# A change to a kernel

A Trainium2 kernel in Tile for eight cores. Each change is traced through the code before it is run; then its result is given, and at the end why.

## The inputs

From the reference program:

~~~python
D_MODEL = 1024
BATCH = 1
SEQ = 128
DEPTH = 1
DEC_BATCH = 1
DEC_SEQ = 2048
PAST_LEN = 128
GRID_W = 64
EPS = 1e-6
A_WIDTH = D_MODEL // 2
A_HEADS = 4
A_DV = A_WIDTH // A_HEADS
A_KWIDTH = A_WIDTH // 2
A_DK = A_KWIDTH // A_HEADS
A_RANK = 16
A_TAU = 16.0
A_CHUNK = 64
B_WIDTH = D_MODEL // 4
B_KSIZE = 31
C_WIDTH = D_MODEL // 4
C_HEADS = 4
C_HEAD_DIM = C_WIDTH // C_HEADS
C_CHUNK = 128
MIX_WIDTH = A_WIDTH + B_WIDTH + C_WIDTH
D_FF = 4 * D_MODEL
N_MOD = 6
IN_SPLITS = (
    A_KWIDTH,
    2 * A_KWIDTH,
    2 * A_KWIDTH + A_WIDTH,
    2 * A_KWIDTH + 2 * A_WIDTH,
    2 * A_KWIDTH + 2 * A_WIDTH + 2 * A_RANK,
    2 * A_KWIDTH + 2 * A_WIDTH + 2 * A_RANK + 2 * B_WIDTH,
)
IN_WIDTH = 2 * A_KWIDTH + 2 * A_WIDTH + 2 * A_RANK + 2 * B_WIDTH + 2 * C_WIDTH
kernel_name = "hybrid_gla_conformer_gmlp_diffusion_step"
_drawn_inputs = setup_float32
def setup_float32(seed: int = 0) -> dict:
    key = jax.random.key(0)
    ks = jax.random.split(key, 32)
    f32 = jnp.float32
    L = DEPTH
    def nrm(k, shape, scale):
        return jax.random.normal(k, shape, f32) * scale
    return {
        "x_prompt": nrm(ks[0], (BATCH, SEQ, D_MODEL), 1.0),
        "x_sample": nrm(ks[1], (DEC_BATCH, DEC_SEQ, D_MODEL), 1.0),
        "c": nrm(ks[2], (DEC_BATCH, D_MODEL), 1.0),
        "state_gla": nrm(ks[3], (DEC_BATCH, DEPTH, 2, A_HEADS, A_DK, A_DV), 1.0),
        "c_ctx": nrm(ks[4], (D_MODEL,), 1.0),
        "w_mod": nrm(ks[5], (L, D_MODEL, N_MOD * D_MODEL), 0.5 * D_MODEL ** -0.5),
        "b_mod": nrm(ks[6], (L, N_MOD * D_MODEL), 0.05),
        "norm1_g": 1.0 + nrm(ks[7], (L, D_MODEL), 0.05),
        "w_in": nrm(ks[8], (L, D_MODEL, IN_WIDTH), D_MODEL ** -0.5),
        "w_a_gate": nrm(ks[9], (L, 2, A_RANK, A_KWIDTH), A_RANK ** -0.5),
        "b_a_gate": nrm(ks[10], (L, 2, A_KWIDTH), 0.5),
        "a_norm_g": 1.0 + nrm(ks[11], (L, A_DV), 0.05),
        "w_dw": nrm(ks[12], (L, B_KSIZE, 1, B_WIDTH), B_KSIZE ** -0.5),
        "b_ln_g": 1.0 + nrm(ks[13], (L, B_WIDTH), 0.05),
        "b_ln_b": nrm(ks[14], (L, B_WIDTH), 0.05),
        "c_ln_g": 1.0 + nrm(ks[15], (L, C_WIDTH), 0.05),
        "c_ln_b": nrm(ks[16], (L, C_WIDTH), 0.05),
        "w_s": nrm(ks[17], (L, C_HEADS, C_CHUNK, C_CHUNK), C_CHUNK ** -0.5),
        "b_s": 1.0 + nrm(ks[18], (L, C_HEADS, C_CHUNK), 0.1),
        "w_out": nrm(ks[19], (L, MIX_WIDTH, D_MODEL), MIX_WIDTH ** -0.5),
        "norm2_g": 1.0 + nrm(ks[20], (L, D_MODEL), 0.05),
        "w_ff1": nrm(ks[21], (L, D_MODEL, D_FF), D_MODEL ** -0.5),
        "w_ff2": nrm(ks[22], (L, D_FF, D_MODEL), D_FF ** -0.5),
        "final_g": 1.0 + nrm(ks[23], (D_MODEL,), 0.05),
    }
def setup_float32(seed=0):
    import zlib
    import numpy as np
    out = dict(_drawn_inputs(seed))
    spreads = {}
    factors = {'state_gla': 8.0,
     'a_norm_g': 6.779,
     'b_ln_g': 8.0,
     'b_ln_b': 8.0,
     'c_ln_g': 8.0,
     'c_ln_b': 8.0,
     'b_s': 5.139,
     'norm2_g': 4.658}
    for name, (base, spread) in spreads.items():
        noise = np.random.default_rng([zlib.crc32(name.encode()), seed]).standard_normal(out[name].shape)
        drawn = base * np.exp(spread * noise) if base else spread * noise
        out[name] = __import__('jax').numpy.asarray(drawn.astype(out[name].dtype))
    for name, factor in factors.items():
        out[name] = (out[name] * factor).astype(out[name].dtype)
    return out
def setup_inputs():
    return {k: jnp.asarray(v).astype(jnp.bfloat16) for k, v in setup_float32(0).items()}
~~~

## The kernel

This version passes the check below.

~~~python
import concourse.bass as bass
from concourse import mybir
BF = mybir.dt.bfloat16
F32 = mybir.dt.float32
AF = mybir.ActivationFunctionType
ALU = mybir.AluOpType
EPS = 1e-6
ALL = [list(range(8))]
def input_shard_spec():
    return {"x_sample": (None, ("core_a", "core_b", "hbm"), None)}
def kernel(tc, ins, outs):
    nc = tc.nc
    PE, ACT, DVE, POOL, SP = nc.tensor, nc.scalar, nc.vector, nc.gpsimd, nc.sync
    pid = nc.partition_id()
    y_prompt, y_sample, new_state = outs
    W_IN, W_OUT, W_F1 = 0, 41984, 41984 + 16384
    SYNC = mybir.DependencyInfo(mybir.DependencyClass.Sync, mybir.DependencyReason.DATA)
    def after(later, earlier, why):
        tc.add_manual_dep(later.ins, earlier.ins.name, SYNC, reason=why)
    with (
        tc.tile_pool(name="wp", bufs=1) as wp,
        tc.tile_pool(name="keep", bufs=1) as kp,
        tc.psum_pool(name="ps", bufs=8) as pp,
    ):
        def ps(shape, dtype=F32, name="ps"):
            return pp.tile(shape, dtype, name=name, tag="ps")
        def kt(shape, dtype, name):
            return kp.tile(shape, dtype, name=name, tag=name)
        mixer = tc.tile_pool(name="mixer", bufs=1)
        mp = mixer.__enter__()
        def mt(shape, dtype, name, bufs=None, tag=None):
            tag = tag or name
            return mp.tile(shape, dtype, name=name, tag=tag) if bufs is None else mp.tile(
                shape, dtype, name=name, tag=tag, bufs=bufs)
        def rstd(out, in_):
            ACT.activation(out=out, in_=in_, func=AF.Ln, bias=epsc[0:out.shape[0], :])
            ACT.activation(out=out, in_=out, func=AF.Exp, scale=-0.5)
        epsc = kt([128, 1], F32, "epsc")
        POOL.memset(epsc[:], EPS)
        mhalf = kt([128, 1], F32, "mhalf")
        POOL.memset(mhalf[:], -0.5)
        stream = []
        DEPTH = 2
        gate = []
        def load(out, in_):
            d = SP.dma_start(out=out, in_=in_)
            if len(stream) >= DEPTH:
                after(d, stream[-DEPTH], "at most two weight loads in flight")
            elif gate:
                after(d, gate[0], "weights behind the first exchange")
            stream.append(d)
        ENG = mybir.EngineType
        order = tc.manual_schedule(engines={ENG.PE, ENG.Activation, ENG.DVE})
        order.__enter__()
        zt = mt([128, 128], BF, "zt")
        DVE.memset(zt[:], 0.0)
        xs = [mt([128, 1024], BF, f"x{i}") for i in range(3)]
        xo = mt([16, 1024], BF, "xo")
        vst = [mt([72, 128], BF, "vst0"), mt([25, 128], BF, "vst1")]
        wm1 = mt([128, 8, 256], BF, "wm1")
        wm2 = wp.tile([128, 8, 512], BF, name="wm2", offset=W_F1 + 16384)
        wmod = ins["w_mod"][0].rearrange("(k p) n -> p k n", p=128)
        xsrc = ins["x_sample"]
        vkeys = ("c", "c_ctx", "b_mod", "norm1_g", "norm2_g", "final_g", "b_ln_g", "b_ln_b", "a_norm_g", "c_ln_g",
                 "c_ln_b")
        voff, vn_, off = {}, {}, 0
        for key in vkeys:
            voff[key] = off
            n = 1
            for d in ins[key].shape:
                n *= d
            vn_[key] = n // 128
            off += n // 128
        assert off == 97
        def vload(eng, key):
            src = ins[key]
            full = src[:] if len(src.shape) == 1 else src[:].flatten()
            o = voff[key]
            dst = vst[0][o:o + vn_[key], :] if o < 72 else vst[1][o - 72:o - 72 + vn_[key], :]
            eng.dma_start(out=dst, in_=full.rearrange("(r p) -> r p", p=128))
        vload(ACT, "c")
        vload(ACT, "c_ctx")
        nc.scalar.preload_act_table_set("gelu_apprx_tanh_and_others")
        SP.dma_start(out=xs[0][:], in_=xsrc[0, 0:128, :])
        SP.dma_start(out=xs[1][:], in_=xsrc[0, 128:256, :])
        for h in range(2):
            SP.dma_start(out=wm1[:, 4 * h:4 * h + 4, :], in_=wmod[:, 4 * h:4 * h + 4, bass.ds(pid * 256, 256)])
        SP.dma_start(out=xs[2][:], in_=ins["x_prompt"][0])
        for key in vkeys[2:4]:
            vload(SP, key)
        ident = kt([128, 128], BF, "ident")
        POOL.memset(ident[:], 1.0)
        POOL.affine_select(out=ident[:], in_=ident[:], compare_op=ALU.is_equal, fill=0.0, base=0,
                           pattern=[[-1, 128]], channel_multiplier=1)
        def vec(key, i=0, n=1):
            return vT[:, voff[key] + i:voff[key] + i + n]
        warm = ps([128, 128])
        def keep_warm(n):
            for _ in range(n):
                PE.matmul(warm[:], zt[:], zt[:], start=True, stop=True)
        keep_warm(24)
        vT = kt([128, 97], F32, "vT")
        cps = ps([128, 16], BF)
        PE.transpose(cps[:], vst[0][0:16, :], ident[0:16, 0:16])
        cth = mt([128, 16], F32, "cth")
        ACT.activation(out=cth[:], in_=cps[:], func=AF.Tanh, scale=0.5)
        chalf = mt([128, 16], F32, "chalf")
        DVE.tensor_single_scalar(out=chalf[:], in_=cps[:], scalar=0.5, op=ALU.mult)
        scT = mt([128, 2, 8], BF, "scT")
        DVE.scalar_tensor_tensor(out=scT[:].rearrange("p a b -> p (a b)"), in0=cth[:], scalar=1.0, in1=chalf[:],
                                 op0=ALU.add, op1=ALU.mult)
        keep_warm(16)
        def modmm(wm, n):
            mps = ps([2, n])
            for k in range(8):
                PE.matmul(mps[:], scT[:, :, k], wm[:, k, :], start=(k == 0), stop=(k == 7))
            return mps
        def modx(mps, n, name):
            mine = mt([2, n], BF, "mine" + name)
            gate.append(DVE.tensor_copy(out=mine[:], in_=mps[:]))
            every = mt([2, 8, n], BF, "every1", tag="evs") if name == "1" else wp.tile(
                [2, 8, n], BF, name="every2", offset=W_F1 + 16384 + 8192)
            with tc.collective(replica_groups=ALL, shared_outs=[every[:]], sems=1) as cc:
                (recv,) = cc.sems
                inc = cc.remote_dma_broadcast_einops(every[:], mine[:], remote_sem=recv, repeat="R p f -> S p R f")
                cc.wait_inc(recv, inc, acquire=[every[:]])
            return every
        def modT(every, n, base, name):
            nch = 8 * n // 128
            tps = ps([128, nch, 2])
            ev = every[:].rearrange("p r (h c) -> p (r h) c", c=128)
            for i in range(nch):
                PE.matmul(tps[:, i, :], ev[:, i, :], ident[0:2, 0:2], start=True, stop=True)
            t = kt([128, 2, nch], F32, "mod" + name)
            for w in range(2):
                DVE.tensor_tensor(out=t[:, w, :], in0=tps[:, :, w], in1=vec("b_mod", base, nch), op=ALU.add)
            return t
        mps1 = modmm(wm1, 256)
        sss = []
        for i in range(3):
            junk = mt([128, 1024], BF, "junk", bufs=2, tag="lx")
            ss = mt([128, 1], F32, f"ss{i}")
            ACT.activation(out=junk[:], in_=xs[i][:], func=AF.Square, accum_out=ss[:])
            sss.append(ss)
        dg = []
        def diag_rstd(i):
            rs = mt([128, 1], F32, f"rs{i}")
            DVE.tensor_scalar(out=rs[:], in0=sss[i][:], scalar1=1.0 / 1024, scalar2=EPS, op0=ALU.mult, op1=ALU.add)
            POOL.tensor_tensor(out=rs[:], in0=rs[:], in1=mhalf[:], op=ALU.pow)
            d = mt([128, 128], BF, f"dg{i}")
            DVE.tensor_scalar(out=d[:], in0=ident[:], scalar1=rs[:], scalar2=None, op0=ALU.mult)
            dg.append(d)
        diag_rstd(0)
        diag_rstd(1)
        ev1 = modx(mps1, 256, "1")
        diag_rstd(2)
        win = ins["w_in"][0].rearrange("(k p) n -> p k n", p=128)
        groups = {"lr": (1536, 1568), "k": (256, 512), "v": (512, 1024), "q": (0, 256), "glu": (1568, 2080),
                  "uv": (2080, 2592), "g": (1024, 1536)}
        wi = {}
        o = W_IN
        for g, (a, b) in groups.items():
            kk = 8 if b - a <= 256 else 4
            wi[g] = []
            for h in range(8 // kk):
                t = wp.tile([128, kk, b - a], BF, name=f"wi_{g}{h}", offset=o)
                o += kk * (b - a) * 2
                wi[g].append(t)
        def load_win(g):
            a, b = groups[g]
            for h, t in enumerate(wi[g]):
                kk = t.shape[1]
                load(t[:], win[:, h * kk:(h + 1) * kk, a:b])
        def W(g, k, a, b):
            kk = wi[g][0].shape[1]
            return wi[g][k // kk][:, k % kk, a:b]
        load_win("lr")
        load_win("k")
        wg = mt([33, 512], BF, "wg")
        DVE.memset(wg[:], 0.0)
        SP.dma_start(out=wg[0:16, 0:256], in_=ins["w_a_gate"][0, 0])
        SP.dma_start(out=wg[16:32, 256:512], in_=ins["w_a_gate"][0, 1])
        SP.dma_start(out=wg[32:33, :], in_=ins["b_a_gate"][:].flatten().rearrange("(o n) -> o n", o=1))
        load_win("v")
        wdr = mt([8, 8, 4, 32], BF, "wdr")
        DVE.memset(wdr[:], 0.0)
        wds = ins["w_dw"][0].rearrange("t o (g c) -> t (o g) c", c=32)
        for t in range(4):
            n = 8 if t < 3 else 7
            SP.dma_start(out=wdr[0:n, :, t, :], in_=wds[t::4])
        wsr = mt([128, 4, 128], BF, "wsr")
        SP.dma_start(out=wsr[:], in_=ins["w_s"][0].rearrange("h p q -> p h q"))
        bsb = mt([128, 2, 128], BF, "bsb")
        for g in range(2):
            SP.dma_start(out=bsb[g * 64:(g + 1) * 64], in_=ins["b_s"][0].rearrange("(ct g) p -> g ct p", g=2)[g]
                         .partition_broadcast(64))
        for key in vkeys[4:]:
            vload(SP, key)
        SP.dma_start(out=xo[:], in_=ins["x_prompt"][0, bass.ds(pid * 16, 16), :])
        load_win("q")
        load_win("glu")
        load_win("uv")
        for h in range(2):
            load(wm2[:, 4 * h:4 * h + 4, :], wmod[:, 4 * h:4 * h + 4, bass.ds(2048 + pid * 512, 512)])
        load_win("g")
        s0 = mt([128, 4, 128], BF, "s0")
        sg = ins["state_gla"][0, 0].rearrange("z (hp g) d v -> z hp g d v", g=2)
        for z in range(2):
            for hp in range(2):
                SP.dma_start(out=s0[:, z * 2 + hp, :], in_=sg[z, hp].rearrange("g d v -> (g d) v"))
        wo = []
        for q in range(4):
            t = wp.tile([128, 2, 1024], BF, name=f"wo{q}", offset=W_OUT + q * 4096)
            load(t[:], ins["w_out"][0].rearrange("(k p) n -> p k n", p=128)[:, 2 * q:2 * q + 2, :])
            wo.append(t)
        f1 = []
        f1s = ins["w_ff1"][0].rearrange("(k p) n -> p k n", p=128)
        def load_f1(j):
            base = W_F1 + j * 16384 if j < 3 else W_IN
            for q in range(4):
                t = wp.tile([128, 8, 256], BF, name=f"f1_{j}{q}", offset=base + q * 4096)
                c0 = j * 1024 + q * 256
                load(t[:], f1s[:, :, c0:c0 + 256])
                f1.append(t)
        load_f1(0)
        msk = mt([128, 2, 128], BF, "msk")
        POOL.memset(msk[:], 1.0)
        POOL.affine_select(out=msk[:, 0, :], in_=msk[:, 0, :], compare_op=ALU.is_ge, fill=0.0, base=0,
                           pattern=[[1, 128]], channel_multiplier=-1)
        POOL.affine_select(out=msk[:, 1, :], in_=msk[:, 1, :], compare_op=ALU.is_ge, fill=0.0, base=0,
                           pattern=[[-1, 128]], channel_multiplier=1)
        half = mt([128, 2], BF, "half")
        POOL.memset(half[:], 1.0 / 16)
        POOL.affine_select(out=half[:, 0:1], in_=half[:, 0:1], compare_op=ALU.is_ge, fill=0.0, base=63,
                           pattern=[[0, 1]], channel_multiplier=-1)
        POOL.affine_select(out=half[:, 1:2], in_=half[:, 1:2], compare_op=ALU.is_ge, fill=0.0, base=-64,
                           pattern=[[0, 1]], channel_multiplier=1)
        lrT = mt([33, 384], BF, "lrT")
        POOL.memset(lrT[32:33, :], 1.0)
        ones_dv = mt([128, 128], BF, "ones_dv")
        POOL.memset(ones_dv[:], 1.0 / 128)
        ones_c = mt([128, 128], BF, "ones_c")
        POOL.memset(ones_c[:], 1.0 / 256)
        cen_o = mt([128, 128], BF, "cen_o")
        POOL.memset(cen_o[:], -1.0 / 256)
        ones_d = kt([128, 128], BF, "ones_d")
        POOL.memset(ones_d[:], 1.0 / 1024)
        o32 = mt([128, 128], BF, "o32")
        POOL.memset(o32[:], 1.0 / 32)
        one = mt([128, 128], BF, "one")
        POOL.memset(one[:], 1.0)
        xcpad = mt([128, 2, 476], BF, "xcpad")
        POOL.memset(xcpad[:], 0.0)
        xcp = mt([128, 2, 158], BF, "xcp")
        POOL.memset(xcp[:], 0.0)
        sfx = mt([128, 9, 4], F32, "sfx")
        POOL.memset(sfx[:], 1.0)
        cmpt = mt([128, 2, 15], F32, "cmpt")
        POOL.memset(cmpt[:], 0.0)
        POOL.memset(cmpt[:, 0, 0:7], 1.0)
        POOL.memset(cmpt[:, 1, 8:15], 1.0)
        xh = mt([128, 8, 384], BF, "xh")
        for k in range(8):
            hp_ = ps([128, 384])
            for i in range(3):
                PE.matmul(hp_[:, i * 128:(i + 1) * 128], xs[i][:, k * 128:(k + 1) * 128], dg[i][:],
                          start=True, stop=True)
            (DVE.tensor_copy if k % 2 else ACT.copy)(out=xh[:, k, :], in_=hp_[:])
        vps0 = ps([128, 72], BF)
        PE.transpose(vps0[:], vst[0][:], ident[0:72, 0:72])
        DVE.tensor_copy(out=vT[:, 0:72], in_=vps0[:])
        xT = kt([128, 8, 272], BF, "xT")
        def raw(k, copy):
            tp = ps([128, 272], BF)
            PE.transpose(tp[:, 0:16], xo[:, k * 128:(k + 1) * 128], ident[0:16, 0:16])
            for i in range(2):
                PE.transpose(tp[:, 16 + i * 128:16 + (i + 1) * 128], xs[i][:, k * 128:(k + 1) * 128], ident[:])
            copy(out=xT[:, k, :], in_=tp[:])
        m1 = modT(ev1, 256, 0, "1")
        A1 = kt([128, 2, 8], F32, "A1")
        for w in range(2):
            DVE.scalar_tensor_tensor(out=A1[:, w, :], in0=m1[:, w, 8:16], scalar=1.0, in1=vec("norm1_g", 0, 8),
                                     op0=ALU.add, op1=ALU.mult)
        hT = mt([128, 8, 400], BF, "hT")
        for k in range(8):
            DVE.tensor_scalar(out=hT[:, k, 16:272], in0=xh[:, k, 0:256], scalar1=A1[:, 0, k:k + 1],
                              scalar2=m1[:, 0, k:k + 1], op0=ALU.mult, op1=ALU.add)
            if k in (2, 5, 7):
                POOL.tensor_scalar(out=hT[:, k, 272:400], in0=xh[:, k, 256:384], scalar1=A1[:, 1, k:k + 1],
                                   scalar2=m1[:, 1, k:k + 1], op0=ALU.mult, op1=ALU.add)
            else:
                ACT.activation(out=hT[:, k, 272:400], in_=xh[:, k, 256:384], func=AF.Identity,
                               scale=A1[:, 1, k:k + 1], bias=m1[:, 1, k:k + 1])
        half32 = mt([128, 2], F32, "half32")
        DVE.tensor_copy(out=half32[:], in_=half[:])
        tri = mt([128, 2, 128], BF, "tri")
        for z in range(2):
            DVE.tensor_scalar(out=tri[:, z, :], in0=msk[:, z, :], scalar1=1.0 / 16, scalar2=half32[:, z:z + 1],
                              op0=ALU.mult, op1=ALU.subtract)
        def zT(grp, c0, n=128, a=16, b=400):
            p = ps([n, b - a])
            for k in range(8):
                PE.matmul(p[:], W(grp, k, c0, c0 + n), hT[:, k, a:b], start=(k == 0), stop=(k == 7))
            return p
        def zN(grp, c, a, b):
            p = ps([128, b - a])
            for k in range(8):
                PE.matmul(p[:], hT[:, k, 16 + c * 128:16 + (c + 1) * 128], W(grp, k, a, b), start=(k == 0),
                          stop=(k == 7))
            return p
        plr = zT("lr", 0, 32)
        ACT.copy(out=lrT[0:32, :], in_=plr[:])
        nc.scalar.preload_act_table_set("natural_log_exp_and_others")
        pk0 = zT("k", 0)
        kT = mt([128, 2, 384], BF, "kT")
        DVE.tensor_copy(out=kT[:, 0, :], in_=pk0[:])
        lps, la = [], []
        for c in range(3):
            lp = ps([128, 512])
            PE.matmul(lp[:], lrT[:, c * 128:(c + 1) * 128], wg[:], start=True, stop=True)
            lps.append(lp)
        def log_gate(c):
            lx = mt([128, 512], F32, "lx", bufs=2)
            ACT.activation(out=lx[:], in_=lps[c][:], func=AF.Abs)
            ACT.activation(out=lx[:], in_=lx[:], func=AF.Exp, scale=-1.0)
            ACT.activation(out=lx[:], in_=lx[:], func=AF.Ln, bias=1.0)
            t = mt([128, 512], BF, f"la{c}")
            DVE.scalar_tensor_tensor(out=t[:], in0=lps[c][:], scalar=0.0, in1=lx[:], op0=ALU.min, op1=ALU.subtract)
            la.append(t)
        log_gate(0)
        pk1 = zT("k", 128)
        DVE.tensor_copy(out=kT[:, 1, :], in_=pk1[:])
        log_gate(1)
        vN = []
        def vload_(c):
            p = zN("v", c, 0, 512)
            t = mt([128, 512], BF, f"vN{c}")
            DVE.tensor_copy(out=t[:], in_=p[:])
            vN.append(t)
        vload_(0)
        log_gate(2)
        vload_(1)
        et = mt([128, 3, 4, 2], F32, "et")
        tot = [ps([128, 2, 4, 2]), None]
        bps = []
        def cumul(c):
            bp = ps([128, 4, 128])
            for zh in range(4):
                PE.matmul(bp[:, zh, :], la[c][:, zh * 128:(zh + 1) * 128], tri[:, zh // 2, :], start=True, stop=True)
            tp = tot[c // 2][:, c % 2]
            for zh in range(4):
                PE.matmul(tp[:, zh, :], la[c][:, zh * 128:(zh + 1) * 128], half[:], start=True, stop=True)
            bps.append(bp)
        kd = []
        def decayed_k(c):
            e = mt([128, 4, 128], BF, f"en{c}", tag=f"en{c % 2}")
            ACT.activation(out=e[:], in_=bps[c][:], func=AF.Exp, scale=-1.0)
            tk = mt([128, 4, 128], BF, f"kd{c}")
            for z in range(2):
                DVE.tensor_tensor(out=tk[:, 2 * z:2 * z + 2, :], in0=e[:, 2 * z:2 * z + 2, :],
                                  in1=kT[:, :, c * 128:(c + 1) * 128], op=ALU.mult)
            kd.append(tk)
        cumul(0)
        cumul(1)
        ACT.activation(out=et[:, 0:2], in_=tot[0][:], func=AF.Exp)
        es = mt([128, 3, 4], F32, "es")
        for z in range(2):
            zz = slice(2 * z, 2 * z + 2)
            near, far = z, 1 - z
            DVE.tensor_tensor(out=es[:, near, zz], in0=et[:, near, zz, 1 - z], in1=et[:, far, zz, z], op=ALU.mult)
            DVE.tensor_copy(out=es[:, far, zz], in_=et[:, far, zz, 1 - z])
        decayed_k(0)
        decayed_k(1)
        def ends(c):
            ke = mt([128, 4, 128], BF, "ke", bufs=2)
            for zh in range(4):
                DVE.tensor_scalar(out=ke[:, zh, :], in0=kd[c][:, zh, :], scalar1=es[:, c, zh:zh + 1], scalar2=None,
                                  op0=ALU.mult)
            return ke
        def turned(ke, copy):
            kp_ = ps([128, 4, 128], BF)
            for zh in range(4):
                PE.transpose(kp_[:, zh, :], ke[:, zh, :], ident[:])
            kn = mt([128, 4, 128], BF, "kn", bufs=2)
            copy(out=kn[:], in_=kp_[:])
            return kn
        def sums(c, kn):
            kv = ps([128, 4, 128])
            for zh in range(4):
                for g in range(2):
                    h = 2 * (zh % 2) + g
                    PE.matmul(kv[g * 64:g * 64 + 64, zh, :], kn[:, zh, g * 64:g * 64 + 64],
                              vN[c][:, h * 128:(h + 1) * 128], start=True, stop=True)
            return kv
        ke0 = ends(0)
        ke1 = ends(1)
        vload_(2)
        kn0 = turned(ke0, ACT.copy)
        kn1 = turned(ke1, DVE.tensor_copy)
        tot[1] = ps([128, 1, 4, 2])
        cumul(2)
        qT = mt([128, 2, 272], BF, "qT")
        DVE.tensor_copy(out=hT[:, :, 0:16], in_=hT[:, :, bass.ds(272 + pid * 16, 16)])
        D = mt([128, 2, 4], F32, "D")
        for c in range(2):
            DVE.tensor_tensor(out=D[:, c, :], in0=et[:, c, :, 0], in1=et[:, c, :, 1], op=ALU.mult)
        msg = mt([128, 4, 129], BF, "msg")
        DVE.tensor_tensor(out=msg[:, :, 128], in0=D[:, 0, :], in1=D[:, 1, :], op=ALU.mult)
        buf = mt([128, 1536], F32, "buf", tag="xh")
        A0s = buf[:, 0:512].rearrange("p (z v) -> p z v", z=4)
        kvs = (sums(0, kn0), sums(1, kn1))
        for z in range(2):
            near, far = z, 1 - z
            ACT.copy(out=A0s[:, 2 * z:2 * z + 2, :], in_=kvs[near][:, 2 * z:2 * z + 2, :])
            for zh in range(2 * z, 2 * z + 2):
                DVE.scalar_tensor_tensor(out=msg[:, zh, 0:128], in0=A0s[:, zh, :], scalar=et[:, far, zh, 1 - z:2 - z],
                                         in1=kvs[far][:, zh, :], op0=ALU.mult, op1=ALU.add)
        evs = mt([128, 8, 516], BF, "evs")
        with tc.collective(replica_groups=ALL, shared_outs=[evs[:]], sems=1) as cc:
            (recv,) = cc.sems
            inc = cc.remote_dma_broadcast_einops(evs[:], msg[:].rearrange("p a b -> p (a b)"), remote_sem=recv,
                                                 repeat="R p f -> S p R f")
            cc.wait_inc(recv, inc, acquire=[evs[:]])
        mod32 = mt([128, 32], BF, "mod32")
        DVE.tensor_tensor(out=mod32[:], in0=ident[:, 0:32], in1=ident[:, 32:64], op=ALU.add)
        for g in range(2, 4):
            DVE.tensor_tensor(out=mod32[:], in0=mod32[:], in1=ident[:, 32 * g:32 * g + 32], op=ALU.add)
        cwp = ps([128, 8, 8])
        for g in range(8):
            PE.matmul(cwp[:, g, :], wdr[:, g].rearrange("q t c -> q (t c)"), ident[0:8, 0:8], start=True, stop=True)
        cw = mt([128, 8, 8], BF, "cw")
        DVE.tensor_single_scalar(out=cw[:], in_=cwp[:], scalar=0.5, op=ALU.mult)
        dgw = wp.tile([128, 8, 8, 32], BF, name="dgw", offset=W_F1 + 2 * 16384)
        for g in range(8):
            POOL.tensor_tensor(out=dgw[:, g], in0=mod32[:].unsqueeze(1).to_broadcast([128, 8, 32]),
                               in1=cw[:, g].unsqueeze(2).to_broadcast([128, 8, 32]), op=ALU.mult)
        for hp in range(2):
            p = zT("q", hp * 128, 128, 0, 272)
            ACT.mul(out=qT[:, hp, :], in_=p[:], mul=0.125)
        ACT.activation(out=et[:, 2:3], in_=tot[1][:], func=AF.Exp)
        for z in range(2):
            zz = slice(2 * z, 2 * z + 2)
            DVE.tensor_copy(out=es[:, 2, zz], in_=et[:, 2, zz, 1 - z])
        decayed_k(2)
        ke2 = ends(2)
        qd = []
        for c in range(3):
            ep = mt([128, 4, 128], BF, "ep", bufs=2)
            ACT.activation(out=ep[:], in_=bps[c][:], func=AF.Exp)
            n = 16 if c == 2 else 128
            q0 = 0 if c == 2 else 16 + c * 128
            tq = mt([128, 4, n], BF, f"qd{c}")
            for z in range(2):
                e = ep[:, 2 * z:2 * z + 2, bass.ds(pid * 16, 16)] if c == 2 else ep[:, 2 * z:2 * z + 2, :]
                DVE.tensor_tensor(out=tq[:, 2 * z:2 * z + 2, :], in0=e, in1=qT[:, :, q0:q0 + n], op=ALU.mult)
            qd.append(tq)
        nc.scalar.preload_act_table_set("gelu_apprx_tanh_and_others")
        ths = []
        for ct in range(2):
            pb = zT("glu", 256 + ct * 128)
            th = mt([128, 384], BF, "th", bufs=2)
            ACT.activation(out=th[:], in_=pb[:], func=AF.Tanh, scale=0.5)
            ths.append(th)
        kn2 = turned(ke2, ACT.copy)
        for ct in range(2):
            th = ths[ct]
            pa = zT("glu", ct * 128)
            rowsv = xcpad[:, ct, 0:470].rearrange("p (r s) -> p r s", s=94)[:, 0:4, 15:79]
            DVE.scalar_tensor_tensor(out=rowsv, in0=th[:, 0:256].rearrange("p (r s) -> p r s", s=64), scalar=1.0,
                                     in1=pa[:, 0:256].rearrange("p (r s) -> p r s", s=64), op0=ALU.add, op1=ALU.mult)
            DVE.scalar_tensor_tensor(out=xcp[:, ct, 15:143], in0=th[:, 256:384], scalar=1.0, in1=pa[:, 256:384],
                                     op0=ALU.add, op1=ALU.mult)
            DVE.tensor_copy(out=xcpad[:, ct, 376:422], in_=xcp[:, ct, bass.ds(pid * 16, 46)])
        xim = wp.tile([128, 8, 472], BF, name="xim", offset=W_F1 + 2 * 16384 + 4096)
        xcd = nc.dram_tensor("xcd", (8, 32, 476), BF)
        POOL.dma_start(out=xcd[:].rearrange("(a g) c l -> (g c) a l", a=2), in_=xcpad[:])
        for t in range(4):
            POOL.dma_start(out=xim[t * 32:(t + 1) * 32], in_=xcd[:, :, t:t + 472].rearrange("g c l -> c g l"))
        vps1 = ps([128, 25], BF)
        PE.transpose(vps1[:], vst[1][:], ident[0:25, 0:25])
        DVE.tensor_copy(out=vT[:, 72:97], in_=vps1[:])
        cen_d = mt([128, 128], BF, "cen_d")
        DVE.tensor_tensor(out=cen_d[:], in0=ident[:], in1=cen_o[:], op=ALU.add)
        wsT = mt([128, 4, 128], BF, "wsT", tag="wg")
        tp = ps([128, 4, 128], BF)
        for h in range(4):
            PE.transpose(tp[:, h, :], wsr[:, h, :], ident[:])
        ACT.copy(out=wsT[:], in_=tp[:])
        rsw = ps([128, 2, 128])
        for ct in range(2):
            for g in range(2):
                PE.matmul(rsw[g * 64:g * 64 + 64, ct, :], one[:, 0:64], wsT[:, 2 * ct + g, :], start=True, stop=True)
        bsf = mt([128, 2, 128], F32, "bsf")
        for ct in range(2):
            DVE.scalar_tensor_tensor(out=bsf[:, ct, :], in0=rsw[:, ct, :], scalar=vec("c_ln_b", ct), in1=bsb[:, ct, :],
                                     op0=ALU.mult, op1=ALU.add)
        wso = mt([128, 4, 16], BF, "wso")
        DVE.tensor_copy(out=wso[:], in_=wsT[:, :, bass.ds(pid * 16, 16)])
        bso = mt([128, 2, 16], F32, "bso")
        DVE.tensor_copy(out=bso[:], in_=bsf[:, :, bass.ds(pid * 16, 16)])
        kv2 = sums(2, kn2)
        Ap = mt([128, 4, 128], BF, "Ap", tag="en1")
        ACT.copy(out=Ap[:], in_=kv2[:])
        ns = new_state[0, 0].rearrange("z (hp g) d v -> z hp g d v", g=2)
        for z in range(2):
            for hp in range(2):
                SP.dma_start(out=ns[z, hp].rearrange("g d v -> (g d) v"), in_=Ap[:, z * 2 + hp, :])
        msko = mt([128, 2, 16], BF, "msko")
        DVE.tensor_copy(out=msko[:], in_=msk[:, :, bass.ds(pid * 16, 16)])
        am = [[None, None] for _ in range(3)]
        for c in range(3):
            n = 16 if c == 2 else 128
            m = msko if c == 2 else msk
            aps = [ps([128, 4, n]) for g in range(2)]
            for zh in range(4):
                for g in range(2):
                    sl = slice(g * 64, g * 64 + 64)
                    PE.matmul(aps[g][:, zh, :], kd[c][sl, zh, :], qd[c][sl, zh, :], start=True, stop=True)
            for g in range(2):
                t = mt([128, 4, n], BF, f"am{c}{g}", tag=(("la0", "la1"), ("la2", "en0"), (None, None))[c][g])
                am[c][g] = t
                DVE.tensor_tensor(out=t[:].rearrange("p (z h) n -> p z h n", z=2),
                                  in0=aps[g][:].rearrange("p (z h) n -> p z h n", z=2),
                                  in1=m[:].unsqueeze(2).to_broadcast([128, 2, 2, n]), op=ALU.mult)
        vga = buf[:, 512:1280].rearrange("p (c w) -> p c w", c=3)
        vgs = [vga[:, c, :] for c in range(3)]
        mv = mt([128, 3, 2], F32, "mv")
        for c in range(3):
            p = zN("uv", c, 256, 512)
            ACT.activation(out=vgs[c], in_=p[:], func=AF.Gelu_apprx_tanh)
        uT = mt([128, 2, 272], BF, "uT")
        for ct in range(2):
            p = zT("uv", ct * 128, 128, 0, 272)
            ACT.activation(out=uT[:, ct, :], in_=p[:], func=AF.Gelu_apprx_tanh)
        mcore = mt([128, 2, 8], F32, "mcore")
        DVE.tensor_copy(out=mcore[:], in_=cmpt[:, :, bass.ds(7 - pid, 8)])
        Wt = mt([128, 9, 4], F32, "Wt")
        Dm = mt([128, 8, 4], F32, "Dm")
        ed = evs[:].rearrange("p r (a b) -> p r a b", b=129)
        for z in range(2):
            zz = slice(2 * z, 2 * z + 2)
            mb = mcore[:, z, :].unsqueeze(2).to_broadcast([128, 8, 2])
            DVE.scalar_tensor_tensor(out=Dm[:, :, zz], in0=ed[:, :, zz, 128], scalar=-1.0, in1=mb, op0=ALU.add,
                                     op1=ALU.mult)
        DVE.tensor_single_scalar(out=Dm[:], in_=Dm[:], scalar=1.0, op=ALU.add)
        for n in range(7):
            j = 6 - n
            DVE.tensor_tensor(out=sfx[:, j, 0:2], in0=sfx[:, j + 1, 0:2], in1=Dm[:, j + 1, 0:2], op=ALU.mult)
            j = 1 + n
            DVE.tensor_tensor(out=sfx[:, j, 2:4], in0=sfx[:, j - 1, 2:4], in1=Dm[:, j - 1, 2:4], op=ALU.mult)
        DVE.tensor_tensor(out=Wt[:, 8, 0:2], in0=sfx[:, 0, 0:2], in1=Dm[:, 0, 0:2], op=ALU.mult)
        DVE.tensor_tensor(out=Wt[:, 8, 2:4], in0=sfx[:, 7, 2:4], in1=Dm[:, 7, 2:4], op=ALU.mult)
        for z in range(2):
            zz = slice(2 * z, 2 * z + 2)
            DVE.tensor_tensor(out=Wt[:, 0:8, zz], in0=sfx[:, 0:8, zz],
                              in1=mcore[:, z, :].unsqueeze(2).to_broadcast([128, 8, 2]), op=ALU.mult)
        djs = []
        for j in range(9):
            if j < 4:
                dj = wp.tile([128, 4, 128], BF, name=f"dj{j}", offset=W_F1 + 2 * 16384 + 11648 + j * 1024)
            else:
                dj = mt([128, 4, 128], BF, f"dj{j}", bufs=2, tag=("ke", "ke", "kn", "kn", "ep")[j - 4])
            if j in (2, 5, 8):
                POOL.tensor_tensor(out=dj[:], in0=ident[:].unsqueeze(1).to_broadcast([128, 4, 128]),
                                   in1=Wt[:, j, :].unsqueeze(2).to_broadcast([128, 4, 128]), op=ALU.mult)
            else:
                DVE.tensor_tensor(out=dj[:], in0=ident[:].unsqueeze(1).to_broadcast([128, 4, 128]),
                                  in1=Wt[:, j, :].unsqueeze(2).to_broadcast([128, 4, 128]), op=ALU.mult)
            djs.append(dj)
        ev2 = modx(modmm(wm2, 512), 512, "2")
        for c in range(3):
            st = mt([128, 6], F32, "st", bufs=2)
            DVE.bn_stats(out=st[:], in_=vgs[c])
            DVE.bn_aggr(out=mv[:, c, :], in_=st[:])
        rv = mt([128, 3], F32, "rv")
        DVE.tensor_single_scalar(out=rv[:], in_=mv[:, :, 1], scalar=EPS, op=ALU.add)
        POOL.tensor_tensor(out=rv[:], in0=rv[:], in1=mhalf[:].to_broadcast([128, 3]), op=ALU.pow)
        G = mt([128, 4, 272], BF, "G")
        for h in range(4):
            p = zT("g", h * 128, 128, 0, 272)
            th = mt([128, 272], BF, "th", bufs=2)
            ACT.activation(out=th[:], in_=p[:], func=AF.Tanh, scale=0.5)
            DVE.scalar_tensor_tensor(out=G[:, h, :], in0=th[:], scalar=1.0, in1=p[:], op0=ALU.add, op1=ALU.mult)
        vns = []
        for c in range(3):
            vn = mt([128, 256], BF, f"vn{c}")
            DVE.tensor_scalar(out=vn[:], in0=vgs[c], scalar1=mv[:, c, 0:1], scalar2=rv[:, c:c + 1],
                              op0=ALU.subtract, op1=ALU.mult)
            vns.append(vn)
        han = mt([128, 1], F32, "han")
        DVE.tensor_single_scalar(out=han[:], in_=vec("a_norm_g"), scalar=0.5, op=ALU.mult)
        mixT = kt([128, 8, 272], BF, "mixT")
        ybf = mt([128, 2, 272], BF, "ybf")
        def conv(ct):
            yp = ps([128, 5, 64])
            for q in range(8):
                for g in range(4):
                    xr = xim[:, 4 * ct + g, 0:470].rearrange("p (r s) -> p r s", s=94)[:, :, 4 * q:4 * q + 64]
                    PE.matmul(yp[32 * g:32 * g + 32], dgw[:, 4 * ct + g, q, :], xr, start=(q == 0), stop=(q == 7))
            ypf = yp[:].rearrange("p a b -> p (a b)")
            ACT.copy(out=ybf[:, ct, 16:272], in_=ypf[:, 0:256])
            ACT.copy(out=ybf[:, ct, 0:16], in_=ypf[:, 256:272])
        conv(0)
        conv(1)
        Sps = []
        def entering(z):
            Sp = ps([128, 2, 128])
            for hp in range(2):
                for j in range(9):
                    zh = 2 * z + hp
                    src = ed[:, j, zh, 0:128] if j < 8 else s0[:, zh, :]
                    PE.matmul(Sp[:, hp, :], djs[j][:, zh, :], src, start=(j == 0), stop=(j == 8))
            Sps.append(Sp)
        spare = mt([128, 2048], BF, "spare", tag="wm1")
        Sn = spare[:, 0:512].rearrange("p (z v) -> p z v", z=4)
        Sf = spare[:, 512:1024].rearrange("p (z v) -> p z v", z=4)
        tzs = [spare[:, 1024 + 272 * i:1296 + 272 * i] for i in range(2)]
        rsb = spare[:, 1568:1840]
        eD = mt([128, 4], F32, "eD")
        for z in range(2):
            zz = slice(2 * z, 2 * z + 2)
            DVE.tensor_tensor(out=eD[:, zz], in0=D[:, z, zz], in1=et[:, 1 - z, zz, z], op=ALU.mult)
        def scaled(z):
            for hp in range(2):
                zh = 2 * z + hp
                ACT.mul(out=Sn[:, zh, :], in_=Sps[z][:, hp, :], mul=et[:, z, zh, z:z + 1])
            for hp in range(2):
                zh = 2 * z + hp
                DVE.scalar_tensor_tensor(out=Sf[:, zh, :], in0=Sps[z][:, hp, :], scalar=eD[:, zh:zh + 1],
                                         in1=A0s[:, zh, :], op0=ALU.mult, op1=ALU.add)
        entering(0)
        sqc = mt([128, 2, 272], BF, "sqc")
        ycs = mt([128, 2, 272], BF, "ycs")
        ycp = []
        for ct in range(2):
            yc = ps([128, 272])
            PE.matmul(yc[:], cen_d[:], ybf[:, ct, :], start=True, stop=False)
            PE.matmul(yc[:], cen_o[:], ybf[:, 1 - ct, :], start=False, stop=True)
            ACT.activation(out=sqc[:, ct, :], in_=yc[:], func=AF.Square)
            ycp.append(yc)
        for ct in range(2):
            ACT.copy(out=ycs[:, ct, :], in_=ycp[ct][:])
        scaled(0)
        entering(1)
        scaled(1)
        COL = ((0, 0), (128, 0), (144, 112))
        varp = ps([128, 3])
        for o, (a, u) in enumerate(COL):
            for ct in range(2):
                PE.matmul(varp[:, o:o + 1], sqc[:, ct, a:a + 128], ones_c[:, 0:1], start=(o == 0 and ct == 0),
                          stop=(ct == 1), skip_group_check=True)
        rsc = mt([128, 3], F32, "rsc")
        DVE.tensor_single_scalar(out=rsc[:], in_=varp[:], scalar=EPS, op=ALU.add)
        POOL.tensor_tensor(out=rsc[:], in0=rsc[:], in1=mhalf[:].to_broadcast([128, 3]), op=ALU.pow)
        for c in range(3):
            n = 16 if c == 2 else 128
            t0 = 0 if c == 2 else 16 + c * 128
            ww, bb = (wso, bso) if c == 2 else (wsT, bsf)
            sv = ps([128, 2, n])
            svb = mt([128, 2, n], BF, f"svb{n}", bufs=2)
            for ct in range(2):
                for g in range(2):
                    h = 2 * ct + g
                    PE.matmul(sv[g * 64:g * 64 + 64, ct, :], vns[c][:, h * 64:h * 64 + 64], ww[:, h, :], start=True,
                              stop=True)
            for ct in range(2):
                DVE.scalar_tensor_tensor(out=svb[:, ct, :], in0=sv[:, ct, :], scalar=vec("c_ln_g", ct), in1=bb[:, ct, :],
                                         op0=ALU.mult, op1=ALU.add)
            POOL.tensor_tensor(out=mixT[:, 6:8, t0:t0 + n], in0=svb[:], in1=uT[:, :, t0:t0 + n], op=ALU.mult)
        dgv = mt([128, 3, 128], BF, "dgv", tag="th", bufs=2)
        for o, (a, u) in enumerate(COL):
            DVE.tensor_scalar(out=dgv[:, o, u:128], in0=ident[:, u:128], scalar1=rsc[:, o:o + 1], scalar2=None,
                              op0=ALU.mult)
        sqs, ogs = [], []
        for hp in range(2):
            ops = []
            for g in range(2):
                h = 2 * hp + g
                op_ = ps([128, 272])
                for c in (2, 0, 1):
                    t0, n = (0, 16) if c == 2 else (16 + c * 128, 128)
                    for z in range(2):
                        PE.matmul(op_[:, t0:t0 + n], vN[c][:, h * 128:(h + 1) * 128], am[c][g][:, 2 * z + hp, :],
                                  start=(c == 2 and z == 0), stop=False, skip_group_check=True)
                ops.append(op_)
            for c in range(2):
                for z in range(2):
                    S = Sn if c == z else Sf
                    for g in range(2):
                        sl = slice(g * 64, g * 64 + 64)
                        PE.matmul(ops[g][:, 16 + c * 128:144 + c * 128], S[sl, 2 * z + hp, :],
                                  qd[c][sl, 2 * z + hp, :], start=False, stop=(c == 1 and z == 1), skip_group_check=True)
            if hp == 0:
                bcv = ps([128, 272])
                for o, (a, u) in enumerate(COL):
                    PE.matmul(bcv[:, a + u:a + 128], one[:], dgv[:, o, u:128], start=True, stop=True)
            for g in range(2):
                sqo = mt([128, 272], BF, "sqo", bufs=4)
                ACT.activation(out=sqo[:], in_=ops[g][:], func=AF.Square)
                og = mt([128, 272], BF, "og", bufs=4)
                DVE.tensor_tensor(out=og[:], in0=ops[g][:], in1=G[:, 2 * hp + g, :], op=ALU.mult)
                sqs.append(sqo)
                ogs.append(og)
        hgb = mt([128, 4], F32, "hgb")
        DVE.tensor_single_scalar(out=hgb[:], in_=vec("b_ln_g", 0, 4), scalar=0.5, op=ALU.mult)
        zhs = []
        for ct in range(2):
            zh_ = mt([128, 272], F32, f"zh{ct}", bufs=2, tag="lx")
            DVE.scalar_tensor_tensor(out=zh_[:], in0=ycs[:, ct, :], scalar=hgb[:, ct:ct + 1], in1=bcv[:], op0=ALU.mult,
                                     op1=ALU.mult)
            ACT.activation(out=tzs[ct], in_=zh_[:], func=AF.Tanh, bias=hgb[:, 2 + ct:3 + ct])
            zhs.append(zh_)
        nc.scalar.preload_act_table_set("natural_log_exp_and_others")
        for ct in range(2):
            DVE.tensor_scalar(out=zhs[ct][:], in0=zhs[ct][:], scalar1=hgb[:, 2 + ct:3 + ct], scalar2=None, op0=ALU.add)
            DVE.scalar_tensor_tensor(out=mixT[:, 4 + ct, :], in0=tzs[ct], scalar=1.0, in1=zhs[ct][:], op0=ALU.add,
                                     op1=ALU.mult)
        mso = ps([128, 272])
        for h in range(4):
            PE.matmul(mso[32 * h:32 * h + 32], ones_dv[:, 0:32], sqs[h][:], start=True, stop=True)
        rso = mt([128, 272], F32, "rso")
        ACT.activation(out=rso[:], in_=mso[:], func=AF.Ln, bias=epsc[:])
        ACT.activation(out=rsb, in_=rso[:], func=AF.Exp, scale=-0.5)
        for k in range(8):
            raw(k, ACT.copy if k > 5 else DVE.tensor_copy)
        m2 = modT(ev2, 512, 16, "2")
        A2 = kt([128, 2, 8], F32, "A2")
        for h in range(4):
            bo = ps([128, 272])
            PE.matmul(bo[:], o32[32 * h:32 * h + 32, :], rsb[32 * h:32 * h + 32, :], start=True, stop=True)
            DVE.scalar_tensor_tensor(out=mixT[:, h, :], in0=ogs[h][:], scalar=han[:], in1=bo[:], op0=ALU.mult,
                                     op1=ALU.mult)
        for w in range(2):
            DVE.scalar_tensor_tensor(out=A2[:, w, :], in0=m2[:, w, 16:24], scalar=1.0, in1=vec("norm2_g", 0, 8),
                                     op0=ALU.add, op1=ALU.mult)
        order.__exit__(None, None, None)
        load_f1(1)
        load_f1(2)
        load_f1(3)
        mixer.__exit__(None, None, None)
        with tc.tile_pool(name="late", bufs=1, reuse_waits="tile") as lp_:
            def lt(shape, dtype, name, bufs=None, tag=None):
                tag = tag or name
                return lp_.tile(shape, dtype, name=name, tag=tag) if bufs is None else lp_.tile(
                    shape, dtype, name=name, tag=tag, bufs=bufs)
            f2 = []
            f2s = ins["w_ff2"][0].rearrange("(k p) n -> p k n", p=128)
            for j in range(16):
                if j < 4:
                    t = wp.tile([128, 2, 1024], BF, name=f"f2_{j}", offset=W_IN + 16384 + j * 4096)
                else:
                    t = lt([128, 2, 1024], BF, f"f2_{j}")
                load(t[:], f2s[:, 2 * j:2 * j + 2, :])
                f2.append(t)
            GRP = ((0, 144), (144, 272))
            SEG = (((1, 0, 16), (0, 16, 144)), ((0, 144, 272),))
            x1T = lt([128, 8, 272], F32, "x1T")
            h2T = [lt([128, 8, b - a], BF, f"h2T{n}") for n, (a, b) in enumerate(GRP)]
            def w_out(n):
                a0, b0 = GRP[n]
                ms2 = ps([128, b0 - a0])
                for i in range(8):
                    p = ps([128, b0 - a0])
                    for k in (6, 7, 4, 5, 0, 1, 2, 3):
                        PE.matmul(p[:], wo[k // 2][:, k % 2, i * 128:(i + 1) * 128], mixT[:, k, a0:b0], start=(k == 6),
                                  stop=(k == 3))
                    for w, a, b in SEG[n]:
                        DVE.scalar_tensor_tensor(out=x1T[:, i, a:b], in0=p[:, a - a0:b - a0], scalar=m2[:, w, i:i + 1],
                                                 in1=xT[:, i, a:b], op0=ALU.mult, op1=ALU.add)
                    sq = lt([128, b0 - a0], BF, f"sq{n}", bufs=2)
                    ACT.activation(out=sq[:], in_=x1T[:, i, a0:b0], func=AF.Square)
                    PE.matmul(ms2[:], ones_d[:], sq[:], start=(i == 0), stop=(i == 7))
                return ms2
            def norm2(n, ms2):
                a0, b0 = GRP[n]
                rs2 = lt([128, b0 - a0], F32, f"rs2{n}")
                rstd(rs2[:], ms2[:])
                for k in range(8):
                    xn = lt([128, b0 - a0], F32, "xn", bufs=2)
                    DVE.tensor_tensor(out=xn[:], in0=x1T[:, k, a0:b0], in1=rs2[:], op=ALU.mult)
                    for w, a, b in SEG[n]:
                        ACT.activation(out=h2T[n][:, k, a - a0:b - a0], in_=xn[:, a - a0:b - a0], func=AF.Identity,
                                       scale=A2[:, w, k:k + 1], bias=m2[:, w, 8 + k:9 + k])
            aT = [lt([128, 32, b - a], BF, f"aT{n}") for n, (a, b) in enumerate(GRP)]
            def ff1(n, j):
                a0, b0 = GRP[n]
                p = ps([128, b0 - a0])
                w1 = f1[j // 2]
                c0 = (j % 2) * 128
                for k in range(8):
                    PE.matmul(p[:], w1[:, k, c0:c0 + 128], h2T[n][:, k, :], start=(k == 0), stop=(k == 7))
                r = lt([128, b0 - a0], BF, f"r{n}", bufs=3)
                ACT.activation(out=r[:], in_=p[:], func=AF.Relu)
                DVE.tensor_tensor(out=aT[n][:, j, :], in0=r[:], in1=r[:], op=ALU.mult)
            msA = w_out(0)
            norm2(0, msA)
            msB = w_out(1)
            norm2(1, msB)
            for j in range(8):
                ff1(0, j)
            for j in range(8):
                ff1(1, j)
            for j in range(8, 32):
                ff1(0, j)
                ff1(1, j)
            OUT = (((16, 144), (0, 16)), ((144, 272),))
            evn = 0
            for n, (a0, b0) in enumerate(GRP):
                ssq = ps([128, 2])
                yps = [ps([b - a, 1024], BF) for a, b in OUT[n]]
                def tail(i, sq, xg):
                    for o, (a, b) in enumerate(OUT[n]):
                        PE.matmul(ssq[0:b - a, o:o + 1], sq[:, a - a0:b - a0], ones_d[:, 0:1],
                                  start=(i == 0 and o == 0), stop=(i == 7), skip_group_check=True)
                        PE.transpose(yps[o][:, i * 128:(i + 1) * 128], xg[:, a - a0:b - a0], ident[:])
                done = None
                for i in range(8):
                    p = ps([128, b0 - a0])
                    for j in range(32):
                        PE.matmul(p[:], f2[j // 2][:, j % 2, i * 128:(i + 1) * 128], aT[n][:, j, :], start=(j == 0),
                                  stop=(j == 31))
                    if done:
                        tail(*done)
                    x2 = lt([128, b0 - a0], F32, f"x2{n}", bufs=2)
                    for w, a, b in SEG[n]:
                        DVE.scalar_tensor_tensor(out=x2[:, a - a0:b - a0], in0=p[:, a - a0:b - a0],
                                                 scalar=m2[:, w, 24 + i:25 + i], in1=x1T[:, i, a:b], op0=ALU.mult,
                                                 op1=ALU.add)
                    sq = lt([128, b0 - a0], BF, f"sq{n}", bufs=2)
                    ACT.activation(out=sq[:], in_=x2[:], func=AF.Square)
                    xg = lt([128, b0 - a0], BF, f"xg{n}", bufs=2)
                    DVE.tensor_scalar(out=xg[:], in0=x2[:], scalar1=vec("final_g", i), scalar2=None, op0=ALU.mult)
                    done = (i, sq, xg)
                tail(*done)
                for o, (a, b) in enumerate(OUT[n]):
                    q = b - a
                    rs3 = lt([128, 1], F32, f"rs3{evn}")
                    rstd(rs3[0:q, :], ssq[0:q, o:o + 1])
                    y = lt([q, 1024], BF, f"y{evn}")
                    ACT.mul(out=y[:, 0:512], in_=yps[o][:, 0:512], mul=rs3[0:q, :])
                    DVE.tensor_scalar(out=y[:, 512:1024], in0=yps[o][:, 512:1024], scalar1=rs3[0:q, :], scalar2=None,
                                      op0=ALU.mult)
                    e = wp.tile([q, 8, 1024], BF, name=f"evY{evn}", offset=W_F1 + evn * 16384)
                    with tc.collective(replica_groups=ALL, shared_outs=[e[:]], sems=1) as cc:
                        (recv,) = cc.sems
                        inc = cc.remote_dma_broadcast_einops(e[:], y[:], remote_sem=recv, repeat="R p f -> S p R f")
                        cc.wait_inc(recv, inc, acquire=[e[:]])
                    if a == 0:
                        SP.dma_start(out=y_prompt[0].rearrange("(r p) d -> p r d", p=16), in_=e[:])
                    else:
                        SP.dma_start(out=y_sample[0].rearrange("(r g p) d -> g p r d", g=2, p=128)[(a - 16) // 128],
                                     in_=e[:])
                    evn += 1
~~~

## The check

Each version is built for the chip and then run in the instruction-level simulator with its race detector on. The run must end, and the outputs must be finite and agree with the reference within bounds. A version can fail by a data race, a semaphore race, a deadlock, NaN or inf, wrong values, a read of memory that it has not written, or a refusal by the build. The simulator fills memory that was never written with NaN and refuses most reads of bytes that still belong to an earlier tile. Tile gives a tile its slot at its first write; tiles of one tag take their slots in the order in which the code first writes them, while other ready work may be reordered; a deadlock over slots is found when the kernel is built.

## Change 1, to the kernel above

~~~diff
--- before.py
+++ after.py
@@ -1,10 +1,12 @@
 import concourse.bass as bass
 from concourse import mybir
+from concourse.replica_groups import get_cc_xor_peer_info
 BF = mybir.dt.bfloat16
 F32 = mybir.dt.float32
 AF = mybir.ActivationFunctionType
 ALU = mybir.AluOpType
 EPS = 1e-6
+NARM = 128
 ALL = [list(range(8))]
 def input_shard_spec():
     return {"x_sample": (None, ("core_a", "core_b", "hbm"), None)}
@@ -843,11 +845,23 @@
                     e = wp.tile([q, 8, 1024], BF, name=f"evY{evn}", offset=W_F1 + evn * 16384)
                     with tc.collective(replica_groups=ALL, shared_outs=[e[:]], sems=1) as cc:
                         (recv,) = cc.sems
-                        inc = cc.remote_dma_broadcast_einops(e[:], y[:], remote_sem=recv, repeat="R p f -> S p R f")
-                        cc.wait_inc(recv, inc, acquire=[e[:]])
+                        for arm in tc.SwitchCoreId([ENG.Pool], n=NARM):
+                            rank = arm.logical % 8
+                            if rank:
+                                to = get_cc_xor_peer_info(arm.logical, rank, node_id_4=arm.node_id_4)
+                                cc.remote_dma(e[:, rank, :], y[:], remote_sem=recv, pid=to.peer_pid,
+                                              routing_id=to.peer_routing_id, dma_engine_mask=to.peer_dma_mask)
+                            else:
+                                inc = 0
+                                for r in range(1, 8):
+                                    me = get_cc_xor_peer_info(arm.logical + r, r, node_id_4=arm.node_id_4)
+                                    inc += bin(me.peer_dma_mask).count("1")
+                                cc.wait_entry_barrier(synchronizes=[e[:]])
+                                cc.wait_inc(recv, inc, acquire=[e[:]])
                     if a == 0:
-                        SP.dma_start(out=y_prompt[0].rearrange("(r p) d -> p r d", p=16), in_=e[:])
+                        yo = y_prompt[0].rearrange("(r p) d -> p r d", p=16)
                     else:
-                        SP.dma_start(out=y_sample[0].rearrange("(r g p) d -> g p r d", g=2, p=128)[(a - 16) // 128],
-                                     in_=e[:])
+                        yo = y_sample[0].rearrange("(r g p) d -> g p r d", g=2, p=128)[(a - 16) // 128]
+                    SP.dma_start(out=yo[:, 0], in_=y[:])
+                    SP.dma_start(out=yo[:, 1:8], in_=e[:, 1:8])
                     evn += 1
~~~

### Trace

1. The hunks, in order.
- Header: imports `get_cc_xor_peer_info` and adds `NARM = 128`, which becomes the arm count of a switch. No memory is touched.
- Exchange: `remote_dma_broadcast_einops(e[:], y[:], ...)` and an unconditional `wait_inc` become a `tc.SwitchCoreId([ENG.Pool], n=NARM)`. Arms with `rank = arm.logical % 8` nonzero send `y` into slot `e[:, rank, :]` of a peer. The arm with rank 0 waits on `recv`. Touched: `y{evn}`, `evY{evn}` and one semaphore per collective.
- Output: one DMA out of `e[:]` becomes two, `yo[:, 0]` from `y[:]` and `yo[:, 1:8]` from `e[:, 1:8]`. They stand after the collective and outside the switch.

2. Import and constants. `ENG` is bound earlier by `ENG = mybir.EngineType`, and `ENG.Pool` is used here for the first time. The helper's body and `SwitchCoreId` are not printed, so their refusals cannot be judged. Arms 0 to 127 give ranks 0..7 sixteen times, so each of the eight cores finds an arm.

3. Does each sender reach the right core? For logical 1 the call is `get_cc_xor_peer_info(1, 1)`; by the helper's name the peer is 1 xor 1 = 0. For logical 5, 5 xor 5 = 0. For logical 7, 7 xor 7 = 0. For logical 13, rank 5, 13 xor 5 = 8, the base of its own group. All sends of a group go to its rank 0, into slots 1 to 7. No slot is named twice, so no two remote writes overlap. No send goes to ranks 1 to 7.

4. Does the receiver's count match? On logical 0 the loop runs r = 1..7 and looks up `get_cc_xor_peer_info(0 + r, r, ...)`, the same arguments that sender r uses. It adds the popcount of `peer_dma_mask`, the mask that sender r passes as `dma_engine_mask`. If each engine in the mask posts one increment, the sum equals what arrives. That agrees with the Trainium skill's DMA page, where each participating engine's last descriptor is a strongly ordered +1 after its data. The body of `remote_dma` is left out, so the unit is not proved by a printed line; both sides at least use one mask. `sems=1` opens a semaphore for each of the three trips, so trip 1 does not reuse a count that the code holds over from trip 0.

5. May a sender write before core 0 has released the bytes? `evY0` starts at `W_F1`, the place of `f1_00`..`f1_03`; `evY1` is at `W_F1 + 16384`, `evY2` at `W_F1 + 32768`. The e tile is 8 × 1024 × 2 = 16384 bytes per partition, so the three do not overlap. The receiver arm has `cc.wait_entry_barrier(synchronizes=[e[:]])`; the sender arms show only `cc.remote_dma`. Whether the latter takes its own wait on the readiness of the peer is in unseen lines. This stays open and carries no verdict.

6. Are `y` and the local slot safe on core 0? `y` is written in halves by `ACT.mul` and `DVE.tensor_scalar`, both tracked, and `SP.dma_start(out=yo[:, 0], in_=y[:])` reads the whole tile. Slot 0 of e is written by nobody now and `e[:, 1:8]` does not read it. `y0`, `y1` and `y2` have their own tags and are not rewritten, so a send still in flight reads stable bytes. On core 0 this closes.

7. The shapes of the new output DMAs. For evn 0, `OUT[0][0] = (16, 144)`, q = 128, `(a - 16) // 128` = 0; `y_sample[0]` has 2048 rows = 8 × 2 × 128, so `yo` is [128, 8, 1024], `yo[:, 0]` is [128, 1024] as `y`, and `yo[:, 1:8]` is [128, 7, 1024] as `e[:, 1:8]`. For evn 1, a = 0, q = 16, 128 rows = 8 × 16: [16, 8, 1024]. For evn 2, a = 144, index 1, again [128, 8, 1024]. Both DMAs are bf16 to bf16 on SP, so the cast rule for that queue is not met. They cover disjoint r and need no order between them. Legal.

8. The same two lines on a core that is not rank 0. Who writes `e[:, 1:8]` on core 3? Before the change, `remote_dma_broadcast_einops` with `repeat="R p f -> S p R f"` filled all eight slots on every core, and every core met `wait_inc`. Now on core 3 the arm has rank 3: it sends `y` to core 0 and does nothing to its own `e`. By step 3 no other core addresses core 3 either. Its arm has neither `wait_entry_barrier` nor `wait_inc`.

9. Is the read on core 3 skipped? `SP.dma_start(out=yo[:, 1:8], in_=e[:, 1:8])` has the indentation of the `if a == 0` block, after the `with` and outside `for arm in ...`. The switch names only `ENG.Pool`, so the SP stream is the same on all eight cores. Core 3 therefore issues the DMA and reads 7 × 1024 × 2 = 14336 bytes of each of 128 partitions of `evY0`, none of which anything wrote under that name.

10. What lies in those bytes on core 3? `f1_00`..`f1_03` at `W_F1` + 0, 4096, 8192 and 12288, loaded by `load_f1(0)` and last read by `ff1` for j = 0..7. For evn 1 the earlier tiles are `f1_10`..`f1_13`, and for evn 2 `f1_20`..`f1_23`. Thus the bytes hold an earlier tile's weights, which the simulator refuses to give to a read, or NaN if taking the slot clears them. The declaration `shared_outs=[e[:]]` may let the dependency tracker treat `e` as produced, but it stores no byte. That does not close the suspicion.

11. Could core 3's output simply not count? Even with finite bytes, core 3 would write its own `y` at r = 0, where core 0's rows belong, and weights in the other seven groups. Only a check that looks at rank 0's outputs alone would ignore this, and the code shows no output spec limiting it to one core. Ignoring the outputs would still leave the read itself, which happens inside the run on seven cores.

12. Other places. The Pool switch sits behind no further Pool compute in the late phase, so no neighbour on that engine is disturbed. The removed block took with it one wait on seven of eight cores, which is the same fact as step 8. Space growth is nil.

13. Weighing. On rank 0 the gather traces well: distinct slots, one mask on both sides, matching shapes. On ranks 1 to 7 the DMA out of `e[:, 1:8]` reads a tile that nothing fills, on every schedule, first at evn 0. Wrong values or NaN in the outputs of those cores would follow only after that read. The unseen send barrier is merely possible. What remains for a pass is a simulator that counts `shared_outs` as written together with a check of core 0 alone. The forecast is a failure by a read of bytes that still hold another tile's data or were never written.

Verdict before the run: it reads memory that it has not written, or goes out of bounds (chance of passing: 27 in 100).

### Result

The version read memory that it had not written, or went out of bounds.

~~~text
concourse.bass_interp.WorkerFailure: Worker process crashed during simulation: 8 (exit code 1)
Worker 8 raised RuntimeError: Attempt to read data for sbuf tensor evY0_2841 (id: 345) accessed memory that's potentially conflicting with
- f1_00_294 (line 223, id: 56)
- f1_01_296 (line 223, id: 57)
- f1_02_298 (line 223, id: 58)
- f1_03_300 (debug: Some(OpDebu
~~~

## Trying a fix

Steps 8 to 10 found this: the refused read is of `evY0_2841`, whose bytes still conflict with `f1_00_294` to `f1_03_300` (the message is cut there). A repair can confine the `e[:, 1:8]` output DMA to the rank that receives, in all three trips.

~~~diff
--- before.py
+++ after.py
@@ -864,4 +864,6 @@
                         yo = y_sample[0].rearrange("(r g p) d -> g p r d", g=2, p=128)[(a - 16) // 128]
                     SP.dma_start(out=yo[:, 0], in_=y[:])
-                    SP.dma_start(out=yo[:, 1:8], in_=e[:, 1:8])
+                    for arm in tc.SwitchCoreId([ENG.Pool], n=NARM):
+                        if arm.logical % 8 == 0:
+                            POOL.dma_start(out=yo[:, 1:8], in_=e[:, 1:8])
                     evn += 1
~~~

Only the arm of rank 0 now reads `e`, after the join and therefore after the largest announced count, and seven sends filled slots 1 to 7 there. The DMA keeps its shapes and moves to Pool, the switch's engine. New risks are the empty arms of the second switch and unwritten output groups on seven cores, should the check compare them. The senders' entry order, open in step 5, could also show. These leave a pass somewhat more likely than not. Chance of passing: 60 in 100.

The patched version failed with a semaphore race.

~~~text
concourse.bass_interp.WorkerRaceCondition: Worker process crashed during simulation: 6 (exit code 1)
Worker 6 raised bass_rust.SemaphoreRace: Pool (I-2848) waits for semaphore $255 monotonic_255 >= 64, which can be met by core 5 (I-2842) (incremented it to 50), core 6 (I-2842) (incremented it to 52), core 0 (I-2842) (incremented it to 54), core 3 (I-2842) (incremented it to 56), core 1 (I-2842) (incremented it to 58), core 2 (I-2842) (incremented it to 60), core 4 (I-2842) (incremented it to 62), core 7 (I-2842) (incremented it to 64) and also by core 6 (I-2842) (incremented it to 52), core 0 (I-2842) (incremented it to 54), core 3 (I-2842) (incremented it to 56), core 1 (I-2842) (incremented [cut]
~~~

### A second try, on top of the first

The first fault is gone, and one that it hid now shows. Semaphore $255 rises by 2 from each of eight cores, 16 a collective. Three broadcasts make 48, so Pool's wait (I-2848) for 64 is likely the entry barrier of `evY0`, met by I-2842's increments, 50 to 64. The second list starts at 52, so it likely ends, past the cut, with one to 66, a signal for `evY1`. A broadcast brought every core data that each peer sent after its own wait. The gather brings data to rank 0 alone, so a sender can open `evY1`'s collective before a peer has waited for 64; the same holds for `evY2`. A repair can order that signal or make it needless. One collective over all three tiles needs no later signal; an acknowledgement would add a second exchange per trip.

~~~diff
--- before.py
+++ after.py
@@ -808,4 +808,5 @@
             OUT = (((16, 144), (0, 16)), ((144, 272),))
             evn = 0
+            gathered = []
             for n, (a0, b0) in enumerate(GRP):
                 ssq = ps([128, 2])
@@ -844,19 +845,4 @@
                                       op0=ALU.mult)
                     e = wp.tile([q, 8, 1024], BF, name=f"evY{evn}", offset=W_F1 + evn * 16384)
-                    with tc.collective(replica_groups=ALL, shared_outs=[e[:]], sems=1) as cc:
-                        (recv,) = cc.sems
-                        for arm in tc.SwitchCoreId([ENG.Pool], n=NARM):
-                            rank = arm.logical % 8
-                            if rank:
-                                to = get_cc_xor_peer_info(arm.logical, rank, node_id_4=arm.node_id_4)
-                                cc.remote_dma(e[:, rank, :], y[:], remote_sem=recv, pid=to.peer_pid,
-                                              routing_id=to.peer_routing_id, dma_engine_mask=to.peer_dma_mask)
-                            else:
-                                inc = 0
-                                for r in range(1, 8):
-                                    me = get_cc_xor_peer_info(arm.logical + r, r, node_id_4=arm.node_id_4)
-                                    inc += bin(me.peer_dma_mask).count("1")
-                                cc.wait_entry_barrier(synchronizes=[e[:]])
-                                cc.wait_inc(recv, inc, acquire=[e[:]])
                     if a == 0:
                         yo = y_prompt[0].rearrange("(r p) d -> p r d", p=16)
@@ -864,6 +850,24 @@
                         yo = y_sample[0].rearrange("(r g p) d -> g p r d", g=2, p=128)[(a - 16) // 128]
                     SP.dma_start(out=yo[:, 0], in_=y[:])
-                    for arm in tc.SwitchCoreId([ENG.Pool], n=NARM):
-                        if arm.logical % 8 == 0:
-                            POOL.dma_start(out=yo[:, 1:8], in_=e[:, 1:8])
+                    gathered.append((e, y, yo))
                     evn += 1
+            with tc.collective(replica_groups=ALL, shared_outs=[e[:] for e, y, yo in gathered], sems=1) as cc:
+                (recv,) = cc.sems
+                for arm in tc.SwitchCoreId([ENG.Pool], n=NARM):
+                    rank = arm.logical % 8
+                    if rank:
+                        to = get_cc_xor_peer_info(arm.logical, rank, node_id_4=arm.node_id_4)
+                        for e, y, yo in gathered:
+                            cc.remote_dma(e[:, rank, :], y[:], remote_sem=recv, pid=to.peer_pid,
+                                          routing_id=to.peer_routing_id, dma_engine_mask=to.peer_dma_mask)
+                    else:
+                        inc = 0
+                        for r in range(1, 8):
+                            me = get_cc_xor_peer_info(arm.logical + r, r, node_id_4=arm.node_id_4)
+                            inc += len(gathered) * bin(me.peer_dma_mask).count("1")
+                        cc.wait_entry_barrier(synchronizes=[e[:] for e, y, yo in gathered])
+                        cc.wait_inc(recv, inc, acquire=[e[:] for e, y, yo in gathered])
+            for arm in tc.SwitchCoreId([ENG.Pool], n=NARM):
+                if arm.logical % 8 == 0:
+                    for e, y, yo in gathered:
+                        POOL.dma_start(out=yo[:, 1:8], in_=e[:, 1:8])
~~~

Only one collective follows the three broadcasts, so $255 should end at 64 and nothing can stand in for a late signal. The three `evY` tiles lie apart at 16384-byte steps and each `y` has its own tag, so all stay valid until the end. The receiver counts three sends from each of seven peers. Risks are a build refusal for several `shared_outs`, an unseen barrier at the kernel's end, and outputs compared on the other seven cores. A pass is somewhat likelier than not. Chance of passing: 62 in 100.

The patched version passed the check.

The run confirms the guard and the single collective together, in the simulator; the patched version was not run on a chip. The guard had already removed the refused read. Why the earlier broadcasts were ordered, and that I-2848 is the entry barrier, remain guesses at left-out lines. The patch cures both faults but orders more than needed: all sends now stand in the code behind the last `y` tile, where the first two exchanges stood before the second group's work. The gather stays.

## Why change 1 failed

The first fault is decided by the check's rule that bytes still held by an earlier tile may not be read. `shared_outs` writes nothing. Before the change, the broadcast filled all eight slots on every core, so the unconditional read was safe there.

The second fault has another rule. A wait for at least a count is safe against a further increment from another core only if that increment is ordered after the wait, or after all the increments that the wait counted. The semaphore named there keeps its value from one collective to the next. In the gather no data returns from rank 0 or from any other peer to a sender, and the report means that some further increment was ordered by neither. That it was a sender's signal for the next collective is inferred, since the list is cut before it. Before the change each exchange brought every core data from all its peers, and this likely gave the order; the lines that would prove it are left out. With one collective after the loop, no further signal of that kind follows.

On a chip (not run) the unconditional DMA would copy old weights into the outputs of ranks 1..7. Whether that harms depends on whether anyone uses them.

The trace in hindsight. The forecast was right about the first failure, and steps 8 to 10 decided it. The trace did not foresee the semaphore race behind it: step 4 looked at the `recv` count of each trip, but not at what orders one collective's readiness signals against the last one's waits.

Step 12 is false: "The removed block took with it one wait on seven of eight cores". The join pads the other arms to the largest announced count, so the later read on those cores still waits; what they lack is data. Step 1's "The arm with rank 0 waits on `recv`" is false as well: `wait_inc` there only declares the count and holds no engine, and it is the read after the switch that waits.

The result settles the doubt of steps 10 and 13 for the simulator: it does not count `shared_outs` as a write. The patched version settles step 11's for this check: ranks 1..7 leave seven groups of their outputs unwritten and the version passes. Step 5's doubt about the senders rested on left-out lines; the patched version keeps the same form of `cc.remote_dma` and passes.

To carry over. When an all-to-all broadcast becomes a gather to one rank, check every read of the receive buffer after the switch: it also runs on the sending ranks, where no one fills the buffer, and a declared count or `shared_outs` writes no bytes. Check as well what orders a sender's next readiness signal after its peers' last wait, since no data comes back to it any more.
